# A change to a kernel

A Trainium2 kernel in Tile. Each change is traced through the code before it is run; then its result is given, and at the end why.

## The inputs

From the reference program:

~~~python
D_MODEL = 1024
BATCH = 1
SEQ = 1024
DEPTH = 1
CTX_LEN = 256
GRID_W = 64
D_MIX = D_MODEL
D_GMLP = D_MIX // 2
G_A = 4
GA_DIM = D_GMLP // G_A
CHUNK_A = 2 * GRID_W
D_MLSTM = D_MIX - D_GMLP
H_B = 4
HV = D_MLSTM // H_B
HK = HV // 2
D_QK = H_B * HK
CONV_W = 3
CHUNK_B = 128
N_GATES = 4 * H_B
D_IN = 2 * D_GMLP + 2 * D_QK + 2 * D_MLSTM + N_GATES
D_FF = 4 * D_MODEL
ALPHA = (2 * DEPTH) ** 0.25
BETA = (8 * DEPTH) ** -0.25
LN_EPS = 1e-5
_first_inputs = first_inputs
_narrow_inputs = first_inputs
DEPTH_2 = 2
HEAD_DIM = 64
ROT_DIM = HEAD_DIM // 4
ROPE_THETA = 500000.0
BLOCK = 128
NORM_EPS = 1e-6
RWKV_HEADS = 6
RWKV_WIDTH = RWKV_HEADS * HEAD_DIM
DECAY_RANK = 64
ICL_RANK = 64
GN_EPS = 64e-5
DECAY_SCALE = math.exp(-0.5)
DSA_HEADS = 4
DSA_WIDTH = DSA_HEADS * HEAD_DIM
IDX_HEADS = 8
IDX_DIM = 32
IDX_ROT_DIM = IDX_DIM // 4
DSA_TOPK = 256
DIL_WINDOWS = (128, 512, 2048)
DIL_RATES = (1, 4, 16)
DIL_GROUPS = 3
DIL_HEADS_PER_GROUP = 2
PLE_DIM = 256
def setup_inputs(seed=0):
    out = dict(first_inputs(seed))
    for name, value in second_inputs(seed + 1).items():
        if name != "x":
            out[name + "_2"] = value
    return out
def setup_inputs(seed=0):
    import zlib
    import numpy as np
    out = dict(_drawn_inputs(seed))
    spreads = {}
    factors = {'norm_g_2': 8.0,
     'rwkv_w_up_2': 200.0,
     'rwkv_a0_2': 8.0,
     'rwkv_a_up_2': 4.734,
     'rwkv_k_k_2': 200.0,
     'rwkv_k_a_2': 8.0,
     'rwkv_r_k_2': 5.496,
     'rwkv_ln_g_2': 200.0,
     'rwkv_ln_b_2': 200.0,
     'ple_norm_g_2': 200.0,
     'p_2': 57.995,
     'rwkv_w0_2': 39.774,
     'ple_w_gate_2': 64.0,
     'ple_w_proj_2': 58.278}
    for name, (base, spread) in spreads.items():
        noise = np.random.default_rng([zlib.crc32(name.encode()), seed]).standard_normal(out[name].shape)
        drawn = base * np.exp(spread * noise) if base else spread * noise
        out[name] = __import__('jax').numpy.asarray(drawn.astype(out[name].dtype))
    for name, factor in factors.items():
        out[name] = (out[name] * factor).astype(out[name].dtype)
    return out
~~~

## The kernel

This version passes the check below. Parts that the changes do not touch are left out, as marked.

~~~python
import math
from contextlib import ExitStack
import numpy as np
import concourse.bass as bass
import concourse.tile as tile
from concourse import mybir
F32 = mybir.dt.float32
F32R = mybir.dt.float32r
I32 = mybir.dt.int32
BF16 = mybir.dt.bfloat16
AF = mybir.ActivationFunctionType
OP = mybir.AluOpType
# ... lines 13 to 78 left out
def prep(a):
    f = {k: np.asarray(v) for k, v in a.items()}
    R = {}
    R["x"] = np.ascontiguousarray(f["x"][0])
    R["ctx"] = np.ascontiguousarray(f["ctx"][0])
# ... lines 84 to 98 left out
    R["vec1"] = V.array()
    R["w_ada"] = wgroups(f["w_ada"][0], 256)
    R["b_ada"] = np.ascontiguousarray(f["b_ada"][0])
    w = f["w_in"][0]
    sl = lambda o, n: w[:, o:o + n]
    R["w_in1"] = wgroups(np.concatenate([sl(1024, 1024), sl(512, 512), sl(0, 512), sl(2048, 512)], axis=1), 256)
# ... lines 105 to 107 left out
    R["w_gate1"] = wgroups(wg, 128)
    R["w_sT"] = np.ascontiguousarray(f["w_s"][0].transpose(2, 0, 1))
    R["b_s"] = np.ascontiguousarray(f["b_s"][0])
    R["w_out1"] = wgroups(f["w_out"][0], 256)
    R["ln1"] = np.ascontiguousarray(np.stack([f["ln1_g"][0], f["ln1_b"][0]]))
    R["ln2"] = np.ascontiguousarray(np.stack([f["ln2_g"][0], f["ln2_b"][0]]))
    R["w1"] = wgroups(f["w1"][0], 256)
    w2 = f["w2"][0]
    R["w2"] = np.ascontiguousarray(np.stack([wgroups(w2[b * 1024:(b + 1) * 1024], 256) for b in range(4)]))
    R["b2"] = np.ascontiguousarray(f["b2"][0])
    R["ident"] = np.eye(128, dtype=np.float32)
    R["consts2"] = const_pack().array()
    R["masks2"] = mask_pack().array()
    f = {k[:-2]: v for k, v in f.items() if k.endswith("_2")}
    wi, wa, wb, we, wo, wg, wpj, pt, up = ([] for _ in range(9))
    V2 = None
    for i in range(2):
# ... lines 125 to 141 left out
        pt.append(f["p"][i, 0].T.reshape(2, 128, 1024).transpose(1, 0, 2))
# ... lines 143 to 149 left out
    R["vec2"] = np.stack(wi)
    R["w2A"] = np.stack(wa)
    R["w2B"] = np.stack(wb)
    R["w2E"] = np.stack(we)
    R["w2o"] = np.stack(wo)
    R["w2g"] = np.stack(wg)
    R["w2p"] = np.stack(wpj)
    R["pT"] = np.ascontiguousarray(np.stack(pt))
    R["up"] = np.stack(up)
    R["fng"] = np.ascontiguousarray(f["final_norm_g"])
    return R, (V.at, V2.at)
# ... lines 161 to 165 left out
class K:
    def __init__(self, tc, I, O, at, dbg=None, stop=None):
        self.tc, self.nc, self.I, self.O = tc, tc.nc, I, O
# ... lines 169 to 175 left out
    def pool(self, es, name, bufs=1, **kw):
# ... lines 177 to 198 left out
    def f(self, name):
        return self.fp.tile([128, 516], F32, name=name, tag="f", bufs=4)
    def xtile(self, pool):
        return pool.tile([128, 1024], F32, name="X", tag="X", bufs=4)
# ... lines 203 to 257 left out
    def bank(self, tag, bufs=2):
        return (self.psd if tag == "pd" else self.ps).tile([128, 512], F32, name=tag, tag=tag, bufs=bufs)
# ... lines 260 to 290 left out
    def make_xt(self, tiles, scale, bias=None, pool=None, tag="pt"):
# ... lines 292 to 308 left out
        tc, nc, I = self.tc, self.nc, self.I
# ... lines 310 to 381 left out
        nc, I = self.nc, self.I
# ... lines 383 to 496 left out
        nc, I = self.nc, self.I
# ... lines 498 to 528 left out
        nc, I = self.nc, self.I
# ... lines 530 to 539 left out
    def uvo(self, h):
        nc, I, xs = self.nc, self.I, self.xs
# ... lines 542 to 564 left out
        for g in range(2):
            pd = self.dense_a(I["w_in1"][6 + g], 256, xs)
            for c in range(2):
                j = 2 * g + c
                pm = self.bank("pt")
# ... lines 570 to 580 left out
    def gates(self):
# ... lines 582 to 631 left out
        for c0, n in ((0, 4), (4, 4), (8, 2)):
            ps = self.bank("pt")
# ... lines 634 to 637 left out
        for c0 in (0, 4):
            ps = self.bank("pt")
# ... lines 640 to 644 left out
        ps = self.bank("pt")
# ... lines 646 to 652 left out
    def mlstm_a(self):
# ... lines 654 to 656 left out
        for cid in (0, 1, 9, 2, 8, 3, 7, 4, 6, 5):
            pk = self.bank("pt")
# ... lines 659 to 683 left out
    def mlstm_b(self):
        nc, pm, C = self.nc, self.pm, self.Cst
        H = []
        for l in range(8):
# ... lines 688 to 768 left out
            if l % 4 == 3:
                for k in range(4):
                    ps = self.bank("pt")
# ... lines 772 to 802 left out
        nc, I = self.nc, self.I
# ... lines 804 to 830 left out
    def mlp(self, h, xs):
        nc, I = self.nc, self.I
        acc = [self.po.tile([128, 2, 1024], F32, name="acc", bufs=2) for _ in range(2)]
        for b in range(4):
# ... lines 835 to 846 left out
            if h == 1 and b == 3 and not self.stop:
                with self.tc.high_priority(offset=100000):
                    self.xs0 = self.in2_prep(0, self.x[:4], "pt")
# ... lines 850 to 867 left out
        nc, I = self.nc, self.I
        cst = self.cst2 = self.es2("cst2", side="right")
        self.sm2 = self.es2("sm2", bufs=3, side="right")
# ... lines 871 to 882 left out
        v2 = cst.tile([128, 2, nv], F32, name="vec2")
        nc.sync.dma_start(v2, I["vec2"].rearrange("l p n -> p l n"))
        self.v2 = []
        for i in range(2):
            V = {n: v2[:, i, o:o + w] for n, (o, w) in self.at2.items()}
            def derive(n, w, f):
                t = cst.tile([128, w], F32, name=f"d_{n}{i}")
                f(t)
                V[n] = t
            ts = nc.vector.tensor_scalar
            derive("omu", 13, lambda t: ts(t, V["mu"], -1.0, 1.0, op0=OP.mult, op1=OP.add))
            derive("hw0", 3, lambda t: ts(t, V["w0"], 0.5, None, op0=OP.mult))
            derive("ha0", 3, lambda t: ts(t, V["a0"], 0.5, None, op0=OP.mult))
            derive("hka", 3, lambda t: ts(t, V["ka"], 0.5, None, op0=OP.mult))
            derive("oka", 3, lambda t: ts(t, V["ka"], -0.5, 1.0, op0=OP.mult, op1=OP.add))
            self.v2.append(V)
        self.one = cst.tile([128, 1], F32, name="one")
        nc.vector.memset(self.one, 1.0)
        self.rm = cst.tile([128, 512], BF16, name="rm")
        nc.vector.memset(self.rm, 1.0)
        nc.vector.memset(self.rm.rearrange("p (c t) -> p c t", t=64)[:, :, 0:1], 0.0)
    def block2(self):
        self.tags = ["pd"]
        nc, I = self.nc, self.I
        self.sm = self.sm2
        self.pr = self.es2("pr", side="right")
        self.pi, self.pd = self.es2("pi"), self.es2("pd")
        n = 128 * 512 + 7 * 4 * (16 * 512 + 16)
        self.inv_d = self.dr.tile([n], F32, name="Ld"), [self.dr.tile([n], F32, name=f"Td{m}") for m in range(2)]
        z = self.f("z")[:, :512]
        nc.gpsimd.memset(z, 0.0)
        for d in self.inv_d[1]:
            nc.sync.dma_start(bass.AP(tensor=d.tensor, offset=d.offset, ap=[[512, 128], [4 * (16 * 512 + 16), 8], [1, 64]]), c8(z))
        self.iY = self.pr.tile([64, 2, 16, 16], F32, name="iY")
        nc.gpsimd.memset(self.iY, 0.0)
        nc.gpsimd.memset(self.iY.rearrange("p m i j -> p m (i j)")[:, :, ::17], 1.0)
        self.ig = self.pr.tile([64, 64], F32, name="ig")
        d = lambda n, shape: {(i, h): self.dr.tile(shape, F32, name=f"{n}{i}{h}") for i in range(2) for h in range(2)}
        self.zd, self.zc, self.gd = d("zd", [512, 1024]), d("zc", [512, 768]), d("gd", [5, 128, 512])
        self.kd = [self.dr.tile([2, 4, 128, 128], F32, name=f"kd{i}") for i in range(2)]
        self.yd, self.ml_d, self.ud = d("yd", [8, 128, 512]), d("ml", [512, 12]), d("ud", [512, 384])
        if self.stop and self.stop.startswith("b2"):
            for j in range(8):
                t = self.xtile(self.xa)
                nc.sync.dma_start(t, I["x_init"][128 * j:128 * j + 128])
                nc.sync.dma_start(self.x_d[128 * j:128 * j + 128], t)
        self.layer = [None, None]
        self.unit, self.rwkv_first = None, 30000
        self.in2(0, 0, None, self.xs0)
        self.branches(0, 0)
        self.in2(0, 1, None)
        self.branches(0, 1)
        if self.stop == "b2br":
            self.rwkv()
            self.flush_y()
            return
        X = self.out2(0, 0)
        if self.stop == "b2full":
            self.out2(0, 1)
            return
        self.in2(1, 0, X)
        self.branches(1, 0)
        X = self.out2(0, 1)
        self.in2(1, 1, X)
        self.rwkv()
        self.branches(1, 1)
        self.out2(1, 0)
        self.tail2(1, 1)
    def flush_y(self):
        for h in range(2):
            for j in range(8):
                t = self.stage("dbg")
                self.nc.sync.dma_start(t, self.yd[0, h][j])
                self.dbg("yT", t, lambda d: d[j, :, 512 * h:512 * h + 512])
    def branches(self, i, h):
        blocks = self.dil(i, h)
        with self.tc.high_priority(offset=1000000):
            R = {}
            def scores(t):
                R[t] = self.dsa_scores(i, h, t)
# ... lines 963 to 969 stand in the diff
            scores(0)
# ... lines 971 to 981 stand in the diff
            self.dsa_attend(i, h, *R[3])
    def stage(self, name):
        return self.f(name)[:, :512]
    def square(self, x, out, ss):
        self.nc.scalar.activation(out, x, AF.Square, accum_out=ss)
    def sums(self):
        return self.sm.tile([128, 4, 4], F32, name="rms_ss")
    def rms(self, ss, n):
        nc = self.nc
        v = self.sm.tile([128, 4], F32, name="rms_v")[:, :n]
        nc.vector.tensor_reduce(v, ss[:, :n], axis=AX.X, op=OP.add)
        nc.vector.tensor_scalar(v, v, 1.0 / D, NORM_EPS, op0=OP.mult, op1=OP.add)
        rs = self.sm.tile([128, 4], F32, name="rms_rs")[:, :n]
        self.rsqrt(rs, v, n)
        return rs
    def shift(self, i, j, ps, z):
        nc, V = self.nc, self.v2[i]
        mu, prev = V["mu"][:, j:j + 1], self.layer[i]["prev"][:, j:j + 1]
        nc.scalar.activation(z, ps, AF.Copy, scale=V["omu"][:, j:j + 1])
        nc.vector.scalar_tensor_tensor(z[:, 1:], ps[:, 0:511], mu, z[:, 1:], op0=OP.mult, op1=OP.add)
        nc.vector.scalar_tensor_tensor(z[:, 0:1], prev, mu, z[:, 0:1], op0=OP.mult, op1=OP.add)
        nc.vector.tensor_copy(prev, ps[:, 511:512])
        return z
    def gate_out(self, i, h, j, ps):
        nc = self.nc
        t = self.stage("tg")
        nc.scalar.activation(t, ps, AF.Tanh, scale=0.5)
        nc.vector.scalar_tensor_tensor(t, t, 1.0, ps, op0=OP.add, op1=OP.mult)
        nc.sync.dma_start(self.gd[i, h][j], t)
    def in2_prep(self, i, X, tag="pd", ss=None):
        nc = self.nc
        if ss is None:
            ss = self.sums()
            for t, x in enumerate(X):
                for g in range(0, 4, 2):
                    self.square(x[:, 256 * g:256 * g + 512], self.stage("sq"), ss[:, t, g:g + 1])
            nc.vector.memset(ss[:, :, 1::2], 0.0)
        rs = self.rms(ss, 4)
        for t, x in enumerate(X):
            if t % 2:
                nc.scalar.mul(x, x, rs[:, t:t + 1])
            else:
                nc.vector.tensor_scalar(x, x, rs[:, t:t + 1], None, op0=OP.mult)
        return self.make_xt(X, lambda k: self.v2[i]["ng"][:, k:k + 1], tag=tag)
    def in2(self, i, h, X, xs=None):
        nc, I, V = self.nc, self.I, self.v2[i]
        if h == 0:
            L = self.layer[i] = {}
            L["Z"] = [self.pr.tile([128, 64], F32, name=f"Z{p}") for p in range(3)]
            L["prev"] = self.pr.tile([128, 13], F32, name="prev", bufs=2)
            for t in L["Z"] + [L["prev"]]:
                nc.gpsimd.memset(t, 0.0)
        L = self.layer[i]
        if X is None and xs is None:
            X = [self.xtile(self.xa) for _ in range(4)], None
            for t, x in enumerate(X[0]):
                nc.sync.dma_start(x, self.x_d[(4 * h + t) * 128:(4 * h + t + 1) * 128])
        xs = xs or self.in2_prep(i, X[0], ss=X[1])
        A = I["w2A"][i]
        zd, zc = (z[i, h].rearrange("(c t p) n -> c p t n", c=2, t=2) for z in (self.zd, self.zc))
        def tok(g, dst, o):
            for c, ps in enumerate(self.dense_b(I["w2B"][i, g], xs)):
                s = self.stage("s")
                nc.scalar.activation(s, ps, AF.Copy)
                nc.sync.dma_start(dst[c][:, :, o:o + 256], s.rearrange("p (t n) -> p t n", t=2))
        def index_keys():
            ps = self.bank(self.dense_tag())
            self.narrow(I["w2E"][i], xs, ps)
            e = self.stage("e")
            nc.scalar.activation(e[:40], ps[64:104], AF.Copy)
            nc.vector.tensor_add(e[:40], e[:40], ps[:40])
            ps = self.bank("pd")
            for t in range(4):
                nc.tensor.transpose(ps[:, 40 * t:40 * t + 40], e[:40, 128 * t:128 * t + 128], self.ident[:40, :40])
            L["ikw", h] = self.pi.tile([128, 4, 40], F32, name="ikw", bufs=2)
            nc.vector.tensor_copy(L["ikw", h], ps[:, :160].rearrange("p (t n) -> p t n", t=4))
        def gates(g):
            for c, ps in enumerate(self.dense_a(A[7 + g], 256, xs)):
                self.gate_out(i, h, 2 * g + c, ps)
        first = [lambda: tok(0, zd, 0), lambda: tok(3, zd, 256), lambda: tok(1, zd, 768), index_keys]
# ... lines 1062 to 1142 left out
    def rwkv_b(self, i, h, p, PC, P, kk, BK, zr, kp, zv, zg):
# ... lines 1144 to 1152 left out
        for x, r in zip(XB, own):
            nc.scalar.activation(c8(x)[r], AR[r, :, 0], AF.Copy)
        bk = BK.rearrange("p c j t -> p c (j t)")
        def products(q):
            c4 = slice(4 * q, 4 * q + 4)
            b4 = lambda m: m[:, None].to_broadcast([m.shape[0], 4, 64])
            for e, (x, y, r, o) in enumerate(zip(XB, YB, own, other)):
# ... lines 1160 to 1177 left out
        def token_major(q):
# ... lines 1179 to 1184 left out
            for r, o, f in zip(own, other, (-1.0, 1.0)):
                nc.scalar.activation(c8(KB[1])[o, c4], v[r, 1], AF.Copy, scale=f)
        def values():
# ... lines 1188 to 1191 left out
            for w, r, o in zip(W, own, other):
# ... lines 1193 to 1231 left out
        for r, f in zip(HEADS, (nc.scalar.copy, nc.vector.tensor_copy)):
# ... lines 1233 to 1238 left out
        for r, f in zip(HEADS, (nc.scalar.mul, nc.vector.tensor_scalar_mul)):
# ... lines 1240 to 1281 left out
    def rwkv_c(self, i, h, p, PC, AR, XB, YB, TT, W, KB, bv, sg):
# ... lines 1283 to 1285 left out
        py = self.bank("py", 1)
        for r, w, f in zip(HEADS, W, (nc.scalar.copy, nc.vector.tensor_copy)):
            f(w[r, 0:64], Z[r])
        for c in range(8):
            cs = slice(c * 64, c * 64 + 64)
            pz = self.bank("pc", 1)
            for r, w, x in zip(HEADS, W, XB):
                nc.tensor.matmul(pz[r, 0:64], x[:, cs], w[:, cs], start=True, stop=True)
            for r, w in zip(HEADS, W):
# ... lines 1295 to 1299 left out
            for r, w, f in zip(HEADS, W, (nc.scalar.copy, nc.vector.tensor_copy)):
                f(w[r, cs], pz[r, 64:128])
            for r, w, k in zip(HEADS, W, KB):
                nc.tensor.matmul(pz[r, 128:192], k[:, cs], w[:, cs], start=True, stop=True)
            for r, w, y in zip(HEADS, W, YB):
                nc.tensor.matmul(py[r, cs], y[:, cs], w[:, cs], start=False, stop=True)
            zt = self.sm.tile([128, 64], F32, name="ch_z", bufs=2)
            if c == 0:
                nc.vector.tensor_add(zt, pz[:, 128:192], Z)
            else:
                nc.vector.scalar_tensor_tensor(zt, z0, PC[:, c - 1:c], pz[:, 128:192], op0=OP.mult, op1=OP.add)
            z0 = zt
            if c == 7:
                nc.vector.tensor_scalar(Z, zt, PC[:, 7:8], None, op0=OP.mult)
            else:
                cs = slice(c * 64 + 64, c * 64 + 128)
                nc.scalar.mul(W[0][HEADS[0], cs], zt[HEADS[0]], PC[HEADS[0], c:c + 1])
                nc.vector.tensor_scalar(W[1][HEADS[1], cs], zt[HEADS[1]], PC[HEADS[1], c:c + 1], None, op0=OP.mult)
            if c == 3 and halves:
                self.rwkv_y(i, h, p, py, bv, sg, 0, 256, "ra")
        self.rwkv_y(i, h, p, py, bv, sg, 256 if halves else 0, 512, "pc")
    def rwkv_y(self, i, h, p, py, bv, sg, t0, t1, tag):
        nc, V = self.nc, self.v2[i]
        col = lambda n: V[n][:, p:p + 1]
        n = t1 - t0
        m = n // 64
        ts = slice(t0, t1)
        tile = lambda n_: self.pr.tile([128, 512], F32, name=n_, tag="lv", bufs=2)[:, :n]
        ch = lambda t: t.rearrange("p (c t) -> p c t", c=m)
        sq = tile("sq")
        nc.scalar.activation(sq, py[:, ts], AF.Square)
        ss = self.sm.tile([128, 8], F32, name="gn_s")[:, :m]
        nc.vector.tensor_reduce(ss, ch(sq), axis=AX.X, op=OP.add)
        nc.vector.tensor_scalar(ss, ss, 1.0 / 64, GN_EPS, op0=OP.mult, op1=OP.add)
        rs = self.sm.tile([128, 8], F32, name="gn_r")
        self.rsqrt(rs[:, :m], ss, m, "c")
        yn = tile("yn")
        nc.vector.tensor_tensor(ch(yn), ch(py[:, ts]), rs[:, :m, None].to_broadcast([128, m, 64]), op=OP.mult)
        ps = self.bank(tag, 1 if tag == "pc" else 2)[:, :n]
        for q in range(m // 2):
            nc.tensor.transpose(ps[:, q * 128:(q + 1) * 128], yn[:, q * 128:(q + 1) * 128], self.ident)
        y = tile("y")
        for o, v in zip(HEADS, ps.rearrange("p (q h t) -> h p q t", h=2, t=64)):
            for e, r in enumerate(HEADS):
                nc.scalar.activation(y.rearrange("p (q e t) -> p q e t", e=2, t=64)[o, :, e], v[r], AF.Identity,
                                     scale=col("lng")[o], bias=col("lnb")[o])
        nc.vector.tensor_add(y, y, bv[:, ts])
        nc.vector.scalar_tensor_tensor(y, y, 0.5, sg[:, ts], op0=OP.mult, op1=OP.mult)
        nc.sync.dma_start(self.yd[i, h][p][:, ts], y)
    def rwkv(self, *unit):
        with self.tc.high_priority(offset=self.rwkv_first):
            u = self.unit and self.rwkv_b(*self.unit)
            self.unit = self.rwkv_a(*unit) if unit else None
            if u:
                self.rwkv_c(*u)
    def dsa_scores(self, i, h, t):
        nc, C, L, pd = self.nc, self.C, self.layer[i], self.pd
        if h == 0 and t == 0:
            L["kT"] = pd.tile([128, 1024], F32R, name="kT"), pd.tile([64, 1024], F32R, name="kTl")
            L["ikT"] = pd.tile([96, 1024], F32R, name="ikT")
            L["vd"] = pd.tile([128, 8, 64], F32, name="vd")
        (kT, kl), ikT, vd, ikw, zd = L["kT"], L["ikT"], L["vd"], L["ikw", h], self.zd[i, h]
        T = 4 * h + t
        S_ = 128 * (T + 1)
        rows = slice(128 * t, 128 * t + 128)
        zn = pd.tile([128, 672], F32, name="zn")
        nc.sync.dma_start(zn[:, 0:320], zd[rows, 0:320])
        nc.sync.dma_start(zn[:, 384:640], zd[rows, 768:1024])
        nc.sync.dma_start(vd[:, T], zd[rows, 320:384])
        nc.gpsimd.tensor_copy(zn[:, 640:672], ikw[:, t, 0:32])
        iw = self.sm.tile([128, 8], F32, name="iw", bufs=2)
        nc.vector.tensor_scalar(iw, ikw[:, t, 32:40], 2.0 ** 26, None, op0=OP.mult)
        self.rope(zn[:, 0:320], 5, 64, "r0", T)
        self.rope(zn[:, 384:672], 9, 32, "ri", T)
        qk = pd.tile([128, 6, 128], F32R, name="qk", tag="st")
        z = zn[:, 0:320].rearrange("p (h w) -> p h w", w=64)
        nc.vector.tensor_copy(qk[:, 0:5, 0:64], z)
        nc.vector.tensor_sub(qk[:, 0:5, 64:128], z, qk[:, 0:5, 0:64].bitcast(F32))
        nc.gpsimd.tensor_copy(qk[:, 5, 0:64], qk[:, 4, 64:128].bitcast(F32))
        nc.gpsimd.tensor_copy(qk[:, 4, 64:128], qk[:, 4, 0:64].bitcast(F32))
# ... lines 1380 to 1386 stand in the diff
        nc.tensor.transpose(ps[0:64, 128:256], qk[:, 5, 0:64].bitcast(F32), self.ident)
        nc.scalar.activation(kT[:, S_ - 128:S_], ps[:, 0:128], AF.Copy)
        nc.scalar.activation(kl[:, S_ - 128:S_], ps[0:64, 128:256], AF.Copy)
        st = pd.tile([128, 9, 96], F32R, name="st")
        ix = zn[:, 384:672].rearrange("p (h w) -> p h w", w=32)
        nc.vector.tensor_copy(st[:, :, 0:32], ix)
        nc.vector.tensor_sub(st[:, :, 32:64], ix, st[:, :, 0:32].bitcast(F32))
        nc.vector.tensor_copy(st[:, 0:8, 64:96], ix[:, 0:8])
        nc.vector.tensor_copy(st[:, 8, 64:96], st[:, 8, 32:64].bitcast(F32))
        nc.vector.tensor_copy(st[:, 8, 32:64], ix[:, 8])
        iqT = pd.tile([96, 8, 128], F32R, name="iqT", tag="sm", bufs=2)
        for b in range(2):
            ps = self.bank("da")
            for hd in range(4):
                nc.tensor.transpose(ps[:96, hd * 128:(hd + 1) * 128], st[:, 4 * b + hd].bitcast(F32), self.ident)
            nc.scalar.activation(iqT[:, 4 * b:4 * b + 4], ps[:96].rearrange("p (a b) -> p a b", a=4), AF.Copy)
        ps = self.bank("da")
        nc.tensor.transpose(ps[:96, :128], st[:, 8].bitcast(F32), self.ident)
        nc.scalar.activation(ikT[:, S_ - 128:S_], ps[:96, :128], AF.Copy)
        acc = pd.tile([128, 1024], F32, name="acc", bufs=2)
        if T >= 2:
            for s0 in range(0, S_, 512):
                n = min(512, S_ - s0)
# ... lines 1410 to 1416 stand in the diff
                        nc.vector.tensor_scalar(a, r[:, :n], iw[:, 0:1], None, op0=OP.mult)
                    else:
                        nc.vector.scalar_tensor_tensor(a, r[:, :n], iw[:, hd:hd + 1], a, op0=OP.mult, op1=OP.add)
            nc.gpsimd.affine_select(acc[:, S_ - 128:S_], acc[:, S_ - 128:S_], pattern=[[-1, 128]],
                                    compare_op=OP.is_ge, fill=-1e37, base=0, channel_multiplier=1)
        else:
            nc.gpsimd.memset(acc[:, :S_], 0.0)
            nc.gpsimd.affine_select(acc[:, S_ - 128:S_], acc[:, S_ - 128:S_], pattern=[[-1, 128]],
                                    compare_op=OP.is_ge, fill=8 * NEG, base=0, channel_multiplier=1)
        return t, qT, acc
    def dsa_attend(self, i, h, t, qT, acc):
        nc, L, pd = self.nc, self.layer[i], self.pd
        (kT, kl), vd = L["kT"], L["vd"]
        nb = 4 * h + t + 1
        S_ = 128 * nb
        rows = slice(128 * t, 128 * t + 128)
        for p in range(2):
            g = pd.tile([128, 128], F32, name="ga")
            nc.sync.dma_start(g, self.gd[i, h][p, :, rows])
            P = []
            for hd in (2 * p, 2 * p + 1):
                q = qT[:, 128 * hd:128 * hd + 128]
                sm = pd.tile([128, 1024], F32, name="sm", bufs=2)
                mx = self.sm.tile([128, 2], F32, name="mx")
                for s0 in range(0, S_, 512):
                    n = min(512, S_ - s0)
                    ps = self.bank("da")
                    nc.tensor.matmul(ps[:, :n], q, kT[:, s0:s0 + n], start=True, stop=False)
                    nc.tensor.matmul(ps[:, :n], q[0:64], kl[:, s0:s0 + n], start=False, stop=True)
                    nc.vector.tensor_tensor_reduce(sm[:, s0:s0 + n], ps[:, :n], acc[:, s0:s0 + n], scale=0.125, scalar=NEG,
                                                   op0=OP.add, op1=OP.max, accum_out=mx[:, s0 // 512:s0 // 512 + 1])
                if S_ > 512:
                    nc.vector.tensor_max(mx[:, 0:1], mx[:, 0:1], mx[:, 1:2])
                nc.vector.tensor_scalar(mx[:, 0:1], mx[:, 0:1], -1.0, None, op0=OP.mult)
                l = self.sm.tile([128, 1], F32, name="l")
                nc.scalar.activation(sm[:, :S_], sm[:, :S_], AF.Exp, bias=mx[:, 0:1], accum_out=l)
                nc.vector.reciprocal(l, l)
                nc.vector.tensor_scalar(sm[:, :S_], sm[:, :S_], l, None, op0=OP.mult)
                P.append(sm)
            y = pd.tile([128, 128], F32, name="ya")
            for b0 in range(0, nb, 4):
                n = min(4, nb - b0)
                pts = []
                for x in P:
# ... lines 1461 to 1467 stand in the diff
                for b in range(n):
                    for r, pt in zip(HEADS, pts):
                        nc.tensor.matmul(po[r], vd[:, b0 + b], pt[:, b * 128:(b + 1) * 128], start=b == 0, stop=b == n - 1)
                if b0:
                    nc.vector.tensor_add(y, y, po)
                    po = y
                elif nb > 4:
                    nc.scalar.activation(y, po, AF.Copy)
            nc.vector.scalar_tensor_tensor(y, po, 0.5, g, op0=OP.mult, op1=OP.mult)
            nc.sync.dma_start(self.yd[i, h][6 + p][:, rows], y)
    def choose(self, *tiles):
        nc, pd = self.nc, self.pd
        col = lambda n, dt=F32, w=2: self.sm.tile([128, w], dt, name=n, bufs=2)
        ts = nc.vector.tensor_scalar
        big = 2.0 ** 103
        junks = [pd.tile([128, 1024], BF16, name="junk", bufs=2)[:, :n] for _, n in tiles]
        c0, sg, k2, kb = col("t_c0"), col("t_sg"), col("t_k2"), col("t_kb")
        nt, dec = col("t_nt"), col("t_dec", I32)
        each = [(j, slice(j, j + 1), x, n, junk) for j, ((x, n), junk) in enumerate(zip(tiles, junks))]
        for j, e, x, n, junk in each:
            ts(junk, x, 0.0, 0.0, op0=OP.is_gt, op1=OP.add, accum_out=c0[:, e])
        ts(sg, c0, 256.0, 2.0, op0=OP.is_ge, op1=OP.mult)
        ts(sg, sg, -1.0, None, op0=OP.add)
        for j, e, x, n, junk in each:
            ts(k2[:, e], sg[:, e], 511.0 - n, None, op0=OP.mult)
            ts(x, x, sg[:, e], -1.0, op0=OP.mult, op1=OP.mult)
        n0 = tiles[0][1]
        ts(kb[:, 0:1], k2[:, 0:1], 0.5, n0 / 2, op0=OP.mult, op1=OP.add)
        nc.vector.memset(nt, -2.0)
        ni = nt.bitcast(I32)
        (_, e0, x0, _, junk0), (_, e1, x1, _, junk1) = each
        for b in range(30, -1, -1):
            s = col("t_s", w=1)
            nc.scalar.activation(junk1, x1, AF.Sign, scale=-1.0, bias=nt[:, e1], accum_out=s)
            ts(junk0, x0, nt[:, e0], 0.0, op0=OP.is_le, op1=OP.add, accum_out=c0[:, e0])
            ts(dec[:, e0], c0[:, e0], kb[:, e0], 2.0 ** b, op0=OP.is_lt, op1=OP.mult)
            ts(dec[:, e1], s, k2[:, e1], 2.0 ** b, op0=OP.is_lt, op1=OP.mult)
            nc.vector.scalar_tensor_tensor(ni, dec, 2 ** (b - 1) if b else 0, ni, op0=OP.bitwise_or, op1=OP.bitwise_xor)
        u, w = col("t_u"), col("t_w")
        nc.vector.scalar_tensor_tensor(u, nt, 2.0 ** -24 * (1 + 2.0 ** -20), nt, op0=OP.mult, op1=OP.add)
        nc.vector.tensor_sub(u, nt, u)
        for j, e, x, n, junk in each:
            c = c0[:, e]
            ts(x, x, -1.0, nt[:, e], op0=OP.mult, op1=OP.add)
            ts(junk, x, 0.0, 0.0, op0=OP.is_gt, op1=OP.add, accum_out=c)
            ts(c, c, 2.0, -1.0 - n, op0=OP.mult, op1=OP.add)
            ts(w[:, e], c, k2[:, e], u[:, e], op0=OP.is_ge, op1=OP.mult)
            ts(x, x, w[:, e], sg[:, e], op0=OP.subtract, op1=OP.mult)
            ts(junk, x, 0.0, 0.0, op0=OP.is_gt, op1=OP.add, accum_out=c)
            ts(c, c, big, -256.0 * big, op0=OP.mult, op1=OP.add)
            ts(junk, x, 0.0, -big, op0=OP.is_equal, op1=OP.mult)
            nc.vector.tensor_tensor_scan(junk, self.one.to_broadcast([128, n]), junk, big, op0=OP.mult, op1=OP.add)
# ... lines 1520 to 1526 stand in the diff
        rows = slice(128 * t, 128 * t + 128)
        g = self.pd.tile([128, 3, 128], F32, name="g")[:, :n]
        nc.sync.dma_start(g, self.gd[i, h][2:2 + n, :, rows].rearrange("j p n -> p j n"))
        ps = self.bank("ra" if (i, h) == (1, 1) else "da")[:, :128 * n]
        for j in range(n):
            nc.tensor.transpose(ps[:, j * 128:(j + 1) * 128], o[:, j * 128:(j + 1) * 128], self.ident)
        nc.vector.scalar_tensor_tensor(g, ps.rearrange("p (j n) -> p j n", j=n), 0.5, g, op0=OP.mult, op1=OP.mult)
        nc.sync.dma_start(self.yd[i, h][3:3 + n, :, rows].rearrange("j p n -> p j n"), g)
    def dil(self, i, h):
        L = self.layer[i]
        if h == 0:
            L["dk0"] = None
        blocks = [(g, j) for g in range(3) for j in range(4)]
        new, last = self.dil_keys(i, h, *blocks[0]), None
        for b, (g, j) in enumerate(blocks):
            cur = new
            s = self.dil_scores(i, h, g, j, *cur)
            if last:
                self.dil_values(i, h, *last)
            if b < 11:
                new = self.dil_keys(i, h, *blocks[b + 1])
            last = g, j, self.dil_turn(s, cur[1]), cur[1], cur[2]
            yield
        self.dil_values(i, h, *last)
        self.dil_join(i, h)
        yield
    def dil_rows(self, g, j, d):
        return d[128 * j:128 * j + 128] if g == 0 else d.rearrange("(n j) c -> j n c", j=4)[j]
    def dil_keys(self, i, h, g, j):
        nc, L, pd = self.nc, self.layer[i], self.pd
        zd, ti = self.zd[i, h], 4 * h + j
        zc = self.dil_rows(g, j, self.zc[i, h])
        zq = pd.tile([128, 256], F32, name="zq")
        dv = pd.tile([128, 2, 128], F32, name="dv", bufs=2)
        key = lambda: pd.tile([128, 128], F32, name="dk0", bufs=4)
        prev = None
        if g == 0:
            rows = slice(128 * j, 128 * j + 128)
            nc.sync.dma_start(zq, zd[rows, 512:768])
            prev = L["dk0"]
            L["dk0"] = own = key()
            nc.sync.dma_start(dv[:, 1], zd[rows, 384:512])
            if prev is not None:
                src = zd[rows.start - 128:rows.start] if j else self.zd[i, 0][384:512]
                nc.sync.dma_start(dv[:, 0], src[:, 384:512])
        else:
            nc.sync.dma_start(zq, zc[:, 256 * g - 256:256 * g])
            vs = slice(384 + 128 * g, 512 + 128 * g)
            nc.sync.dma_start(dv[:, 1], zc[:, vs])
            if h:
                prev = key()
                nc.sync.dma_start(prev, self.kd[i][g - 1, j])
                nc.sync.dma_start(dv[:, 0], self.dil_rows(g, j, self.zc[i, 0])[:, vs])
            own = key()
        self.rope(zq, 4, 64, "r1" if g else "r0", ti)
        ps = self.bank("da")
        for b in range(2):
            nc.tensor.transpose(ps[:, b * 128:(b + 1) * 128], zq[:, b * 128:(b + 1) * 128], self.ident)
        qT = pd.tile([128, 128], F32, name="dq", bufs=2)
        nc.scalar.activation(qT, ps[:, :128], AF.Copy)
        nc.scalar.activation(own, ps[:, 128:256], AF.Copy)
        if g and h == 0:
            nc.sync.dma_start(self.kd[i][g - 1, j], own)
        return qT, [(0, prev), (1, own)] if prev is not None else [(1, own)], dv
    def dil_scores(self, i, h, g, j, qT, ks, dv):
        nc, pd = self.nc, self.pd
        n = 128 * len(ks)
        mk = self.C["dm2" if g == 2 else "dm0"][:, 256 - n:]
        s = pd.tile([128, 2, 256], F32, name="ds")
        mt = self.sm.tile([128, 4], F32, name="d_ml")
        nm = self.sm.tile([128, 2], F32, name="d_nm")
        for hd in range(2):
            r = slice(64 * hd, 64 * hd + 64)
            ps = self.bank("da")
            for q, (b, kt) in enumerate(ks):
                nc.tensor.matmul(ps[:, 128 * q:128 * q + 128], qT[r], kt[r], start=True, stop=True)
            nc.vector.tensor_tensor_reduce(s[:, hd, :n], ps[:, :n], mk, scale=0.125, scalar=NEG, op0=OP.add,
                                           op1=OP.max, accum_out=mt[:, hd:hd + 1])
        nc.vector.tensor_scalar(nm, mt[:, 0:2], -1.0, None, op0=OP.mult)
        for hd in range(2):
# ... lines 1607 to 1610 left out
    def dil_turn(self, s, ks):
# ... lines 1612 to 1617 left out
        pt = self.pd.tile([128, 512], F32, name="dPT", tag="dPT")
        nc.scalar.activation(pt[:, :256 * nb], ps[:, :256 * nb], AF.Copy)
        return pt
    def dil_values(self, i, h, g, j, pt, ks, dv):
        nc, nb = self.nc, len(ks)
        po = self.bank("da")
        for hd in range(2):
            for b, (w, _) in enumerate(ks):
                q = hd * nb + b
                nc.tensor.matmul(po[:, hd * 64:hd * 64 + 64], pt[:, q * 128:(q + 1) * 128],
# ... lines 1628 to 1632 left out
        nc, pd, ml, ud = self.nc, self.pd, self.ml_d[i, h], self.ud[i, h]
# ... lines 1634 to 1662 left out
        X = self.prep2(i, h, *self.mix2(i, h, 0, 4))
# ... lines 1664 to 1668 left out
        X = []
# ... lines 1670 to 1680 left out
        X, rows, cs, ys = self.rows2(i, h, t0, nt)
# ... lines 1682 to 1696 left out
        X, rows, cs, ys = self.rows2(i, h, 2, 2)
# ... lines 1698 to 1717 left out
    def prep2(self, i, h, X, rows, cs, ss, tag="pd"):
        nc, I, V = self.nc, self.I, self.v2[i]
# ... lines 1720 to 1730 left out
    def end2(self, i, h, X, rows, hr, xs, pT):
        nc, I = self.nc, self.I
# ... lines 1733 to 1754 left out
        for t, (r, x) in enumerate(zip(rows, X)):
# ... lines 1756 to 1763 left out
def kernel(**inputs):
# ... lines 1765 to 1767 left out
    R, at = prep(inputs)
    arrays, I = {}, {}
    for name, a in R.items():
        a = np.ascontiguousarray(a)
        arrays[f"in_{name}_dram"] = a
        I[name] = nc.dram_tensor(f"in_{name}_dram", a.shape, mybir.dt.from_np(a.dtype), kind="ExternalInput").ap()
# ... lines 1774 to 1778 left out
~~~

## The check

Each version is built for the chip and then run in the instruction-level simulator with its race detector on. The run must end, and the outputs must be finite and agree with the reference within bounds. A version can fail by a data race, a semaphore race, a deadlock, NaN or inf, wrong values, a read of memory that it has not written, or a refusal by the build. The simulator fills memory that was never written with NaN and refuses most reads of bytes that still belong to an earlier tile. Tile gives a tile its slot at its first write; tiles of one tag take their slots in the order in which the code first writes them, while other ready work may be reordered; a deadlock over slots is found when the kernel is built. The race detector takes semaphore waits and drains, with what follows from them, as order. Queue order serves between TensorE's matmuls and transposes, except in the row-tile case below; on another engine it does not order a compute instruction's write after an earlier compute instruction's read, whatever the distance. It also counts as data races, when nothing orders them, two engines on one PSUM bank and 32-partition quadrant, reads included; two matmuls from different row tiles of one tiling mode into one bank and quadrant; and two Pool instructions in which different Q7 cores both read or both write the same 16 partitions, the cores being counted from each operand's start partition. A wait on an engine's compute instruction covers its earlier compute instructions. Most reads of SBUF or PSUM bytes last written under another tensor's name are refused, padding included.

## Change 1, to the kernel above

~~~diff
--- before.py
+++ after.py
@@ -963,7 +963,9 @@
             def choose(t):
                 n = [128 * (4 * h + u + 1) for u in (t, t + 1)]
                 if 4 * h + t >= 2:
-                    self.choose(*((R[u][2][:, :m], m) for u, m in zip((t, t + 1), n)))
+                    masks = self.choose(*((R[u][2][:, :m], m) for u, m in zip((t, t + 1), n)))
+                    for u, m in zip((t, t + 1), masks):
+                        R[u] = R[u][:2] + (m,)
             def dil(n):
                 for _ in range(n):
                     next(blocks, None)
@@ -971,11 +973,11 @@
             scores(1)
             choose(0)
             dil(4)
+            scores(2)
             self.dsa_attend(i, h, *R[0])
-            scores(2)
             dil(2)
+            scores(3)
             self.dsa_attend(i, h, *R[1])
-            scores(3)
             choose(2)
             dil(7)
             self.dsa_attend(i, h, *R[2])
@@ -1380,7 +1382,7 @@
         ps = self.bank("da")
         for b in range(4):
             nc.tensor.transpose(ps[:, b * 128:(b + 1) * 128], qk[:, b].bitcast(F32), self.ident)
-        qT = pd.tile([128, 512], F32R, name="qT", bufs=2)
+        qT = pd.tile([128, 512], F32R, name="qT", bufs=3)
         nc.scalar.activation(qT, ps, AF.Copy)
         ps = self.bank("da")
         nc.tensor.transpose(ps[:, 0:128], qk[:, 4].bitcast(F32), self.ident)
@@ -1410,7 +1412,7 @@
                 for hd in range(8):
                     ps = self.bank("da")
                     nc.tensor.matmul(ps[:, :n], iqT[:, hd], ikT[:, s0:s0 + n], start=True, stop=True)
-                    r = pd.tile([128, 512], F32, name="r", bufs=2)
+                    r = pd.tile([128, 512], F32, name="r", tag="PT", bufs=3)
                     nc.scalar.activation(r[:, :n], ps[:, :n], AF.Relu)
                     a = acc[:, s0:s0 + n]
                     if hd == 0:
@@ -1461,7 +1463,7 @@
                     ps = self.bank("da")
                     for b in range(n):
                         nc.tensor.transpose(ps[:, b * 128:(b + 1) * 128], x[:, (b0 + b) * 128:(b0 + b + 1) * 128], self.ident)
-                    pt = pd.tile([128, 512], F32, name="PT", bufs=2)
+                    pt = pd.tile([128, 512], F32, name="PT", tag="PT", bufs=3)
                     nc.scalar.activation(pt[:, :n * 128], ps[:, :n * 128], AF.Copy)
                     pts.append(pt)
                 po = self.bank("da")[:, :128]
@@ -1520,7 +1522,8 @@
             ts(junk, junk, c, -big, op0=OP.is_le, op1=OP.mult)
             nc.vector.scalar_tensor_tensor(junk, x, 0.0, junk, op0=OP.is_equal, op1=OP.mult)
             ts(x, x, 0.0, -big, op0=OP.is_lt, op1=OP.mult)
-            nc.vector.tensor_add(x, x, junk)
+            nc.vector.tensor_add(junk, x, junk)
+        return junks
     def finish(self, i, h, t, o):
         nc = self.nc
         n = o.shape[1] // 128
~~~

### Trace

1. The hunks in order.
 - `branches`, `choose(t)`: the return of `self.choose` now replaces element 2 of `R[u]`, so attention reads the BF16 `junk` tiles (tag `junk`, bufs=2) instead of `acc`.
 - `branches`, order: `scores(2)` moves before `dsa_attend(R[0])`, and `scores(3)` before `dsa_attend(R[1])`. Tags touched include `acc`, `qT`, `sm` (also `iqT`), `PT`, `st`, `zn`, `iw`, PSUM `da`.
 - `qT` goes from bufs=2 to 3.
 - `r` moves from its own two slots to tag `PT`, bufs=3.
 - `PT` goes from two slots to the same three.
 - `choose`, end: the sum goes into `junk` and the list `junks` is returned.

2. Does the BF16 mask carry the right values? Before the add, `x` is 0 or -2^103 through `op0=OP.is_lt, op1=OP.mult`. `junk` is 0 or -2^103 from `is_le` times -big, and-ed by `op1=OP.mult` with `is_equal`. The two are non-zero at different elements, and 2^103 is a power of two inside BF16's range. The add with `junk` as both output and input is elementwise at identical addresses. The consumer, `nc.vector.tensor_tensor_reduce(sm..., ps[:, :n], acc[:, s0:s0 + n], ...)`, has one PSUM input and one SBUF input, and VectorE computes in fp32 internally. The values hold.

3. Are the mask lengths and lifetimes right? For h=1, t=0, `n` = [640, 768], and each `junk` is sliced to its own `n`. Attention at t reads up to S_ = 128*(4h+t+1) = 640 for t=0 and 768 for t=1, so the lengths match. The two `junk` slots are next written by `choose(2)`, which stands after `dsa_attend(R[0])` and `dsa_attend(R[1])` in the code. Each release can therefore happen first.

4. Space: `r` gives up 2 × 2048 bytes per partition, `PT` gains 2048 and `qT` gains 2048. The net is zero.

5. `qT` order: `scores(0)`, `(1)` and `(2)` fill three slots. The fourth, in `scores(3)`, needs the release of `qT` 0, whose last reader is `dsa_attend(R[0])`. That call stands before `scores(3)`, so this ring closes by itself.

6. Now `acc`: `pd.tile([128, 1024], F32, name="acc", bufs=2)` was not enlarged. The third `acc` is written in `scores(2)` and needs the slot of `acc` 0. Who still reads `acc` 0 at that point?
 - h=1: T=4 and 5. `if 4 * h + t >= 2` holds at t=0, `self.choose` runs, and `R[0][2]` becomes a `junk`. The last access to `acc` 0 is inside `choose(0)`, before `scores(2)`. That case is free.
 - h=0: T=0 and 1. At `choose(0)`, `4 * h + t` is 0, so the body is skipped and no rebinding takes place. `R[0][2]` is still the FP32 `acc` 0, written by `nc.gpsimd.memset(acc[:, :S_], 0.0)` and `affine_select`. Its reader is `dsa_attend(0, 0, *R[0])`, which now comes after `scores(2)` in the code.

7. Might Tile simply run `dsa_attend(R[0])` first, as other ready work? That requires that none of its tiles queue behind a tile of `scores(2)` in the same tag. Running `scores(2)` at i=0, h=0: T=2, S_=384, one `s0` trip with n=384, eight heads.
 - `iqT` 2 takes a `sm` slot and is read until the head-7 matmul.
 - hd=0: `da` bank, matmul, Relu into `r` 0 (first `PT` slot). Then `nc.vector.tensor_scalar(a, r[:, :n], iw[:, 0:1], ...)` is the first write of `acc` 2. It needs a slot, and both are held: `acc` 0 by `dsa_attend(R[0])` and `acc` 1 by `dsa_attend(R[1])`.
 - hd=1 and hd=2: `r` 1 and `r` 2 fill the other two `PT` slots. Their `scalar_tensor_tensor` reads and writes `a`, so it waits behind hd=0.
 - hd=3: the matmul fills a `da` bank, and its Relu needs a fourth `PT` tile. `r` 0 is not released, because its reader is the blocked `tensor_scalar`.
 - hd=4: the matmul fills the second `da` bank (`def bank(self, tag, bufs=2)`).
 - hd=5: the matmul needs a third bank, but hd=3's is not read yet. It stops.

8. `dsa_attend(R[0])` begins each head with `ps = self.bank("da")` and a matmul into it. That bank is first written after the `da` tiles of hd=5, 6 and 7 of `scores(2)`, since one tag is first written in code order. The tensor_tensor_reduce that reads `acc` 0 needs that matmul.
 The circle is: `acc` 2's first write → release of `acc` 0 → attend(0)'s reduce → attend(0)'s `da` tile → `da` of hd=5 → hd=3's Relu → a `PT` slot → release of `r` 0 → `acc` 2's first write.

9. Could a more generous ring break it? A second arc exists. attend(0) needs `PT` tiles for its own transposes, queued behind all eight `r`. Its second `sm` tile also competes with `iqT` 2, which is held until the hd=7 matmul, and the pair `P` needs two. So the `sm` ring of two blocks as well: one slot goes to `iqT` 2 and one to the first `sm`. Priority cannot help, since everything stands under the same `high_priority(offset=1000000)` and ready order does not alter tag order.

10. Before the change, `dsa_attend(R[0])` stood ahead of `scores(2)`. Its `da`, `sm` and `PT` tiles came first, it read `acc` 0, and the slot was released. The third `acc` then followed, so the old order had no circle.

11. Remaining places. `r` and `PT` sharing three slots is fine where `acc` is available: each `r` is consumed by its own VectorE op, and `pts` holds two at a time. `scores(3)` at h=0 repeats the same fault with `acc` 1 and `dsa_attend(R[1])`, but is never reached. `choose(2)` at h=0 has T=2, so rebinding happens there.

12. Weighing: the values, lengths, space and `junk` lifetimes hold. The one fault is that the rebinding frees `acc` only where `choose` runs, while the moved `scores(2)` also relies on it at h=0. That lies in the first `branches(0, 0)`, is independent of schedule, and is a slot cycle to be found while the kernel is built. A deadlock is the forecast.

Verdict before the run: it deadlocks (chance of passing: 4 in 100).

### Result

The version deadlocked.

~~~text
DeadlockException: Deadlock detected!
Tile t_nt_22931 (needed by I-22942, InstMemset from kernel.py::1498) is waiting for a slot of tag 't_nt' (without tag= or offset=, a tile's tag is its name) of pool 'sm2' (bufs=2); all of that tag's slots are held by t_nt_17617, t_nt_21809.
Tile zq_17402 (needed by I-17404, InstDMACopy from kernel.py::1576) is waiting for a slot of tag 'zq' (without tag= or offset=, a tile's tag is its name) of pool 'pd' (bufs=1); all of that tag's slots are held by zq_17360.
Tile acc_17219 (needed by I-17224, InstTensorScalarPtr from kernel.py::1419) is waiting for a slot of tag 'acc' (without tag= or offset=, a tile's tag is its name) of pool 'pd' (bufs=2); all of that tag's slots are held by acc_16898, acc_16961.
Tile r_17237 (needed by I-17238, InstActivation from kernel.py::1416) is waiting for a slot of tag 'PT' of pool 'pd' (bufs=3); all of that tag's slots are held by r_17222, r_17227, r_17232.
Tile da_17245 (needed by I-17246, InstMatmult from kernel.py::1414) is waiting for a slot of tag 'da' (without tag= or offset=, a tile's tag is its name) of pool 'ps2' (bufs=2); all of that tag's slots are held by da_17235, da_17240.
Tile dv_17361 (needed by I-17363, InstDMACopy from kernel.py::1578) is waiting for a slot of tag 'dv' (without tag= or offset=, a tile's tag is its name) of pool 'pd' (bufs=2); all of that tag's slots are held by dv_17089, dv_17137.
Tile ga_17301 (needed by I-17302, InstDMACopy from kernel.py::1437) is waiting for a slot of tag 'ga' (without tag= or offset=, a tile's tag is its name) of pool 'pd' (bufs=1); all of that tag's slots are held by ga_17263.
Tile g_18113 (needed by I-18114, InstDMACopy from kernel.py::1532) is waiting for a slot of tag 'g' (without tag= or offset=, a tile's tag is its name) of pool 'pd' (bufs=1); all of that tag's slots are held by g_18102.
[cut]
~~~

## Trying a fix

Steps 6 to 8 found this fault. `acc_17219` is the third `acc` at line 1419, held off by `acc_16898` and `acc_16961`. `r_17237` behind three `r` tiles and `da_17245` behind two banks are the circle's other arcs. At h=0 the first two `acc` tiles need an early release.

~~~diff
--- before.py
+++ after.py
@@ -1426,4 +1426,7 @@
             nc.gpsimd.affine_select(acc[:, S_ - 128:S_], acc[:, S_ - 128:S_], pattern=[[-1, 128]],
                                     compare_op=OP.is_ge, fill=8 * NEG, base=0, channel_multiplier=1)
+            mask = pd.tile([128, 1024], BF16, name="junk", bufs=2)
+            nc.vector.tensor_copy(mask[:, :S_], acc[:, :S_])
+            acc = mask
         return t, qT, acc
     def dsa_attend(self, i, h, t, qT, acc):
~~~

For T = 0 and 1 the copy is the last reader of `acc`, so `scores(2)` and `scores(3)` find free slots. The two `junk` slots are next taken in `choose(2)`, after both attends, and no space is added. The copied values are 0 or 8 * NEG, of which rounding to BF16 should leave a mask. The remaining risks are the unprinted value of NEG and a hidden slot cycle in the moved order; both look small. Chance of passing: 88 in 100.

The patched version passed the check.

The pass confirms that the copy for T = 0 and 1 removes the slot cycle, that no cycle hidden behind it stops the build, and that the masks stay within the check's bounds; the patched version was not run on a chip. The patch cures the fault and keeps the moved order for both values of h. It gives up nothing of the change, at the price of one VectorE copy in each of two `scores` calls per layer. The same lines mend the `scores(3)` pair, so no other printed place needs a patch.

## Why change 1 failed

The deciding rule is Tile's, and the message agrees with it: tiles of one tag are first written in code order, and a slot is freed only after its tile's last access. Before the change each attend stood ahead of the `scores` call that needed its `acc` slot, so at h=0 it could read the mask and release the slot although `choose(0)` skips its body.

On a chip. The build stops while the instructions are being ordered, so no program exists and nothing reaches a chip.

The trace in hindsight. The forecast was right. Steps 6 to 8 decided it, and the message confirms them. Two points go beyond the printed message: step 9's second arc through `sm` and `PT`, and step 11's claim that `scores(3)` repeats the fault at h=0, which was not run. The patched version frees both `acc` tiles before the two moved calls, so that second pair is covered too. Its pass also supports steps 2 to 5 on mask values, lengths, space and the `qT` ring within the check, though no run tested those hunks alone.

To carry over. When a producer is moved ahead of a consumer because a tile is now released early, check that the early release happens on every branch and trip, here h=0 where `choose(0)` skips its body, and count the tag's slots there.
